# A change to a kernel

A Trainium2 kernel in raw Bass. Each change is traced through the code before it is run; then its result is given, and at the end why.

## The inputs

From the reference program:

~~~python
D_MODEL = 1024
BATCH = 1
SEQ = 256
DEPTH = 1
GRID_W = 64
CTX_LEN = 256
D_MIX = D_MODEL
D_FOURIER = D_MIX // 4
FOURIER_GROUPS = 4
D_FG = D_FOURIER // FOURIER_GROUPS
HEAD_DIM = 64
NA_HEADS = (D_MIX // 2) // HEAD_DIM
D_NA = NA_HEADS * HEAD_DIM
D_CONV = D_MIX - D_FOURIER - D_NA
CONV_WIDTH = 3
D_IN_PROJ = D_FOURIER + 3 * D_NA + 3 * D_CONV
NA_KH = 8
NA_KW = 16
NA_QB = 16
NA_KB = 32
N_GROUPS = 4
EXPERTS_PER_GROUP = 8
N_EXPERTS = N_GROUPS * EXPERTS_PER_GROUP
TOP_K = 2
D_EXPERT = 512
EPS = 1e-6
NEG_INF = -1e30
DEPTH_2 = 4
N_HEADS = D_MODEL // HEAD_DIM
SWA_KV_HEADS = max(1, N_HEADS // 8)
N_MIXERS = 3
SB_BLOCK = 128
MOBA_BLOCK = 256
MOBA_TOPK = 3
MOBA_QCHUNK = 16
SWA_WINDOW = 128
ROPE_THETA = 10000.0
D_FF = -(-8 * D_MODEL // (3 * 256)) * 256
_drawn_inputs = setup_inputs
def setup_inputs(seed=0):
    out = dict(first_inputs(seed))
    for name, value in second_inputs(seed + 1).items():
        if name != "x":
            out[name + "_2"] = value
    return out
def setup_inputs(seed=0):
    import zlib
    import numpy as np
    out = dict(_drawn_inputs(seed))
    spreads = {}
    factors = {'norm2': 2.68,
     'rpb': 8.0,
     'b_rg': 8.0,
     'b_re': 5.396,
     'norm_gain_2': 4.065,
     'moba_qk_gain_2': 8.0,
     'swa_qk_gain_2': 8.0,
     'swa_sinks_2': 200.0}
    for name, (base, spread) in spreads.items():
        noise = np.random.default_rng([zlib.crc32(name.encode()), seed]).standard_normal(out[name].shape)
        drawn = base * np.exp(spread * noise) if base else spread * noise
        out[name] = __import__('jax').numpy.asarray(drawn.astype(out[name].dtype))
    for name, factor in factors.items():
        out[name] = (out[name] * factor).astype(out[name].dtype)
    return out
~~~

## The kernel

This version passes the check below. Parts that the changes do not touch are left out, as marked.

~~~python
from contextlib import ExitStack
import numpy as np
import concourse.bass as bass
from concourse import mybir
F32 = mybir.dt.float32
F32R = mybir.dt.float32r
ALU = mybir.AluOpType
ACT = mybir.ActivationFunctionType
AX = mybir.AxisListType
P = 128
D = 1024
KT = D // P
T = 256
TT = T // P
HD = 64
# ... lines 16 to 30 left out
RING = 3
SLOT = 4096
# ... lines 33 to 46 left out
N_CONST = _at
# ... lines 48 to 63 left out
FIRST = {}
_at = 0
for _name, _n, _ in PHASES:
    FIRST[_name] = _at
    _at += _n
def build(nc, ins, out):
    layers = range(LAYERS)
    ctx = ExitStack()
    with ctx:
        offset = {}
# ... lines 74 to 80 left out
        const = sb("const_sb", [P, N_CONST])
# ... lines 82 to 85 left out
        xT = sb("xT", [P, KT, T])
        xsq = sb("xsq", [P, KT, T])
        xn = sb("xn", [P, KT, T])
        hT = sb("hT", [P, KT, T])
        rinv = sb("rinv", [P, T])
        mixT = sb("mixT", [P, KT, T])
        work = sb("work", [P, 3, 4 * 2 * T])
# ... lines 93 to 103 left out
        stat = sb("stat", [P, 8, 4])
# ... lines 105 to 115 left out
        bank = [ctx.enter_context(nc.psum_tensor(f"bank{i}", [P, 512], F32)) for i in range(8)]
        def cst(name, lo=0, n=None):
            a, b = CONST[name]
            return const[:, a + lo:(a + lo + n) if n else b]
# ... lines 120 to 123 left out
        prob = work[:, 1, :].rearrange("p (c n) -> p c n", c=4)
# ... lines 125 to 160 left out
        full = split_views(ring, xsq, xn, hT, mixT, work, qk, qn, qr, vv)
        part = split_views([as_parts(f"ring{s}", [P, SLOT]) for s in range(RING)],
# ... lines 163 to 172 left out
        part["xsq"], part["hT"], part["hid"] = tiles_at("xsq", KT), tiles_at("hT", KT), tiles_at("work", FT)
        part["hid_hi"] = [tiles_at(n, 2) for n in ("qk", "qn", "qr")] + [tiles_at(n, KT)[:, 2 * c:2 * c + 2, :] for n in ("xn", "hT") for c in range(4)]
        mix_hi, mix_lo = tiles_at("work", KT, 2 * KT * T), tiles_at("mixT", KT)
# ... lines 176 to 180 left out
        second_gu_hi = [nc.alloc_sbuf_tensor_at(f"second_gu_hi{f}", [P, KT, P], F32R, offset=offset["work"] + 4 * (2 * KT * T + f * KT * P))[:, :, :]
                        for f in range(2)]
        gained_hi, gained_lo = tiles_at("work", KT), tiles_at("work", KT, KT * T)
# ... lines 184 to 199 left out
        ctxT = ada_ring[1][:, KT * T:2 * KT * T].rearrange("p (k t) -> p k t", k=KT)
# ... lines 201 to 203 left out
        used = [sem(f"used{s}") for s in range(RING)]
# ... lines 205 to 215 left out
        sq_ready, ssq_done, ln_ms, rinv_ready, xn_ready, h_ready = (
            sem(n) for n in ("sq_ready", "ssq_done", "ln_ms", "rinv_ready", "xn_ready", "h_ready"))
        y_done, x_done = sem("y_done"), sem("x_done")
        pool_made, row_made, half_copied = (sem(n) for n in ("pool_made", "row_made", "half_copied"))
        mix_pe, mix_dve, dft_act = (sem(n) for n in ("mix_pe", "mix_dve", "dft_act"))
        na = {n: sem("na_" + n) for n in (
            "qk_proj", "qk_ready", "v_ready", "scores", "s_ready", "step", "m_ready", "e_ready", "p_ready",
            "t_done", "pt_act", "o_done", "q_landed", "k_landed", "q_used", "row_ready", "row_done", "vt_ready", "ada_ready")}
        sk = {n: sem("sb_" + n) for n in (
            "qk_ready", "v_ready", "scores", "zm_ready", "spread", "ln", "sp_ready", "sp_high", "sp_low", "suffix",
            "w_ready", "a_ready", "o_done", "o_ready")}
        sf = {n: sem("sf_" + n) for n in (
            "qk_proj", "squared", "ssum", "ln", "rinv", "qn_ready", "rope", "rot", "qr_ready", "v_ready", "scores",
            "s_ready", "mx", "m_ready", "sink_in", "e_ready", "rs", "p_ready", "t_done", "pt_act", "pt_dve",
            "o_done", "o_ready")}
# ... lines 231 to 239 left out
        attn_hi, attn_lo, o_low, piece_used = (sem(n) for n in ("attn_hi", "attn_lo", "o_low", "piece_used"))
        w_hi, w_lo, h_hi, h_lo, f_hi, f_lo, tile_done = (
            sem(n) for n in ("w_hi", "w_lo", "h_hi", "h_lo", "f_hi", "f_lo", "tile_done"))
# ... lines 243 to 247 left out
        def split_count(i, step, down=False):
            return (GU + KT) * i + (GU if down else 0) + step
        def wait_chunk(eng, n, r=0):
            eng.wait_ge(landed[n % RING], 16 * (n // RING + 1) + 16 * r)
        def wait_used(eng, n, r=0):
            eng.wait_ge(used[n % RING], n // RING + 1 + r)
# ... lines 254 to 271 left out
        def gu_hi(step, f):
            if step == 0:
                return first_gu_hi[f] if f < 2 else w_out_hi[f - 2]
            return second_gu_hi[f] if step == 1 and f < 2 else part["whi"][f]
        def down_hi(step, f):
# ... lines 277 to 283 stand in the diff
            with eng.If(fits == 1):
                packed()
                if rest:
                    rest()
            with eng.Else():
# ... lines 289 to 293 left out
                if last:
                    last()
# ... lines 296 to 315 left out
        FOURS = PAIRS // 2
# ... lines 317 to 356 left out
        def split_before(layer):
            return sum(KINDS[i] in SPLIT for i in range(layer))
        V_PIECES = 8
        PIECES = V_PIECES + 2 * PAIRS
        def piece_splits(layer):
            return 3 * NA_PAIRS + 8 + 8 * layer + PIECES * split_before(layer)
        def out_splits(layer):
            return piece_splits(layer) + PIECES * (KINDS[layer] in SPLIT)
        def split_norms(layer, ffn):
            return 2 * KT + 6 + KT * (2 * layer + split_before(layer + ffn))
        def piece_chunk(layer, p):
            return FIRST[f"v_{layer}"] + p // 4 if p < V_PIECES else FIRST[f"qk_{layer}"] + (p - V_PIECES) // 4
        def wait_piece_used(eng, layer, p):
            if p % 4 == 3:
                wait_used(eng, piece_chunk(layer, p))
            else:
                eng.wait_ge(piece_used, PIECES * 3 // 4 * split_before(layer) + p // 4 * 3 + p % 4 + 1)
# ... lines 374 to 379 stand in the diff
        ctx_tiles = nc.alloc_sbuf_tensor_at("ctx_parts", [P, 2, KT, T], F32R, offset=offset["ada_ring1"])
        x_parts, ctx_parts = (part["xsq"], part["hT"]), (ctx_tiles[:, 1, :, :], ctx_tiles[:, 0, :, :])
        vt = gact[0][:, :, :].rearrange("p a n -> p (a n)")
        def tiles_in(name, n):
            return nc.alloc_sbuf_tensor_at(name + "_tiles", [P, n, T], F32R, offset=offset[name])[:, :, :]
# ... lines 385 to 388 left out
        x_hi, x_lo = (t.rearrange("p k t -> p (k t)") for t in x_parts)
        out_hi = [[w_pair_hi[0].rearrange("p k n -> p (k n)"), w_pair_hi[1].rearrange("p k n -> p (k n)"),
                   w_pair_hi[2].rearrange("p k n -> p (k n)"), x_hi[:, 0:KT * P]],
                  [nc.alloc_sbuf_tensor_at("out_hi4", [P, KT * P], F32R, offset=offset["qk"])[:, :], x_lo[:, 0:KT * P],
                   nc.alloc_sbuf_tensor_at("out_hi5", [P, KT * P], F32R, offset=offset["gact1"])[:, :], x_lo[:, KT * P:2 * KT * P]]]
        @block.sync
        def _(sp):
# ... lines 396 to 402 left out
            for name, count, width in PHASES:
# ... lines 404 to 408 left out
                if name == "ada_head":
                    for step in range(count):
                        load(step, 0)
                        for dst, src, landed_in in between[step]:
                            sp.dma_start(dst, src).then_inc(landed_in, 16)
# ... lines 414 to 465 left out
        def _(pool):
# ... lines 467 to 484 left out
            pool.wait_ge(mix_pe, 3)
# ... lines 486 to 509 left out
                if i + 1 in layers:
                    for m in range(12 * (i + 1) + 1, 12 * (i + 2)):
                        chunk(m)
# ... lines 513 to 523 stand in the diff
                pe.wait_ge(sq_added, (KT - 2) * (e - 4))
                mm(b[:, 0:T], cst("ones"), xsq[:, 0, :], start=True, stop=False)
                if between:
                    between()
                pe.wait_ge(sq_ready, tiles_before(e) + KT)
# ... lines 529 to 534 stand in the diff
                    pe.wait_ge(sq_ready, KT * 3 + k + 1)
                    a = mm(bank[3][:, 0:T], cst("ones"), xsq[:, k, :], start=k == 0, stop=k == KT - 1)
                    b = mm(bank[2][:, 0:T], norm_sq[:, k, :], xsq[:, k, :], start=k == 0, stop=k == KT - 1)
                a.then_inc(ssq_done, 1)
                b.then_inc(ssq_done, 1)
            def project(dst, w, lo, h, ready=None):
                for k in range(KT):
                    if ready is not None:
                        pe.wait_ge(h_ready, ready + k + 1)
                    m = mm(dst, w[:, k, lo:lo + P], h[:, k, :], start=k == 0, stop=k == KT - 1)
                return m
            def rows(dst, w, lo, n, h, t0=0, t1=TT, ready=None):
                for t in range(t0, t1):
                    for k in range(KT):
                        if ready is not None and t == t0:
                            pe.wait_ge(h_ready, ready + k + 1)
                        m = mm(dst[:, t, :], h[:, k, t * P:(t + 1) * P], w[:, k, lo:lo + n], start=k == 0, stop=k == KT - 1)
                return m
            def split_product(dst, w, x, start, stop, shared=False):
                for a, b in ((0, 0), (0, 1), (1, 0)):
                    m = mm(dst, w[a], x[b], start=start and (a, b) == (0, 0), stop=stop and a == 1, skip_group_check=shared)
                return m
# ... lines 557 to 563 left out
            def chunk3(n, cols):
                return slot(n)[:, 0:KT * cols].rearrange("p (k n) -> p k n", k=KT)
# ... lines 566 to 637 left out
            def ada(n, dst, r=0):
                wait_chunk(pe, n, r)
                four_tiles(dst, c_wide, chunk3(n, 512)).then_inc(used[n % RING], 1)
# ... lines 641 to 672 left out
            for c in range(2):
                m = mm(bank[6 + c][:, :], cst("ones"), c_spread[:, 512 * c:512 * (c + 1)], start=True, stop=True)
            m.then_inc(na["row_done"], 1)
            n = FIRST["mix"]
            wait_chunk(pe, n)
            rows(bank[0][:, :].rearrange("p (t n) -> p t n", t=TT), chunk3(n, 512), 0, T, hT, ready=0).then_inc(mix_pe, 1)
# ... lines 679 to 693 stand in the diff
            for c in range(2):
                for t in range(TT):
                    m = mm(bank[4 + c][:, :], f3[:, t, c * P:(c + 1) * P], cst("dft", t * 2 * T, 2 * T), start=t == 0, stop=t == TT - 1)
            m.then_inc(mix_pe, 1)
            n0 = FIRST["na"]
            def pair_project(dst, x, j, tokens, ready=None):
                pe.wait_ge(attn_lo, 3 * j + x + 1)
                lo = w_pair_lo[x].rearrange("p (k n) -> p k n", k=KT)
                for k in range(KT):
                    if ready is not None:
# ... lines 704 to 717 stand in the diff
                for k in range(2):
                    m = mm(bank[4 + f][:, 0:T], wf[:, k, f * P:(f + 1) * P], prob[:, k, 0:T], start=k == 0, stop=k == 1)
            m.then_inc(mix_pe, 1)
            pe.wait_ge(mix_dve, 1)
            def na_pair(j, first, last):
                if not first and not last:
                    pair_project(bank[0][:, 0:T], 0, j, x_parts).then_inc(na["q_used"], 1)
                    pair_project(bank[0][:, T:2 * T], 1, j, x_parts)
                    pair_project(bank[2][:, 0:T], 1, j, ctx_parts).then_inc(na["qk_proj"], 1)
                if not last:
                    if not first:
                        pe.wait_ge(na["v_ready"], j)
                    pair_project(bank[1][:, 0:T], 2, j, x_parts)
                if last:
# ... lines 732 to 739 stand in the diff
                    m.then_inc(na["t_done"], 1)
                if not last:
                    pair_project(bank[1][:, T:2 * T], 2, j, ctx_parts).then_inc(used[n0 % RING], 1)
                if last:
                    pe.wait_ge(na["v_ready"], j)
# ... lines 745 to 747 left out
                if not first:
                    pe.wait_ge(na["pt_act"], j)
                    pe.wait_ge(na["v_ready"], j)
# ... lines 751 to 774 left out
            for d in range(KT):
# ... lines 776 to 778 left out
                elif d % 4 == 3:
                    m.then_inc(used[(FIRST["out_0"] + d // 4) % RING], 1)
# ... lines 781 to 866 left out
            def expert(e, h, p):
                pe.wait_ge(comb_sel, e + 1)
                mm(bank[3][:, 0:T], cst("ones")[0:E, :], comb_e[:, 0:T], start=True, stop=True).then_inc(comb_bc, 1)
                w_gu = [expert_chunk(c, h, p).rearrange("p (k n) -> p k n", k=4) for c in range(2)]
# ... lines 871 to 888 left out
            def turn_comb():
                pe.wait_ge(comb_made, 1)
                for b in range(4, 8):
                    mm(bank[b][:, :], cst("ones"), qr[:, :], start=True, stop=False, skip_group_check=True)
                for t in range(TT):
                    m = nc.tensor.transpose(bank[0][0:E, t * P:(t + 1) * P], comb[:, t, :], cst("ident"))
                m.then_inc(comb_turned, 1)
                pe.wait_ge(comb_ready, 1)
# ... lines 897 to 907 stand in the diff
                            if k0 == 0:
                                wait_ada(pe, m)
                                pe.wait_ge(x_done, KT * (1 + 2 * i) + KT - 2)
                            r = four_tiles(group_bank("entry", 0), c2_wide, ada_buffer(m).rearrange("p (k n) -> p k n", k=KT), k0, k1)
                            if k1 == 4:
                                r.then_inc(ada_used, 1)
                        norm_of_sums(4 + 2 * i, lambda: entry_rows(0, 1), lambda: entry_rows(1, 4))
                    x0 = KT * (3 + i - split_before(i))
                    base = epoch(i)
                    def sb_values(c):
                        for kk in range(4):
# ... lines 919 to 921 left out
                            pe.wait_ge(attn_lo, piece_splits(i) + p + 1)
                            for k in range(2):
                                at = 2 * kk + k
                                if c == 0:
                                    pe.wait_ge(h_hi, split_norms(i, False) + at + 1)
# ... lines 927 to 930 left out
                                if c == 0:
                                    pe.wait_ge(h_lo, split_norms(i, False) + at + 1)
                                for t in range(TT):
                                    m = mm(bank[(1, 4)[c] + t][:, :], part["hT"][:, at, t * P:(t + 1) * P], hi[:, k, :], start=False, stop=at == KT - 1)
                            m.then_inc(piece_used if kk < 3 else used[piece_chunk(i, p) % RING], 1)
                    def sb_queries(j):
                        for f in range(2):
# ... lines 938 to 940 left out
                            pe.wait_ge(attn_lo, piece_splits(i) + p + 1)
# ... lines 942 to 944 left out
                            m.then_inc(piece_used if p % 4 < 3 else used[piece_chunk(i, p) % RING], 1)
                    def sb_output(j):
                        pe.wait_ge(sk["a_ready"], base + j + 1)
                        if j == 0:
                            pe.wait_ge(sk["v_ready"], 4 * (split_before(i) + 1))
# ... lines 950 to 956 left out
                        m.then_inc(sk["o_done"], 1)
                    def sb_suffix(j):
                        pe.wait_ge(sk["sp_low"], base + j + 1)
# ... lines 960 to 964 left out
                        m.then_inc(sk["suffix"], 1)
                    def sb_scores(j):
                        if j == 0:
                            pe.wait_ge(sk["v_ready"], 4 * (split_before(i) + 1))
                        else:
                            pe.wait_ge(sk["zm_ready"], base + j)
                        pe.wait_ge(sk["qk_ready"], base + j + 1)
# ... lines 972 to 975 left out
                        m.then_inc(sk["scores"], 1)
                    def sb():
# ... lines 978 to 996 left out
                        pe.wait_ge(sk["zm_ready"], base + PAIRS)
                        early = KT - 2 if i else 3
                        out_high(i, 0, 0, early)
                        sb_suffix(PAIRS - 1)
# ... lines 1001 to 1019 stand in the diff
                            m = mm(bank[2][:, x * T:(x + 1) * T], cst("bandones"), four_sq[:, f * T:(f + 1) * T], start=f == 0, stop=f == 1)
                        m.then_inc(sf["ssum"], 1)
                    def moba_scores(g):
                        pe.wait_ge(sf["qr_ready"], 2 * g + 2)
                        if g == 0:
                            pe.wait_ge(sk["v_ready"], 4 * (split_before(i) + 1))
# ... lines 1026 to 1033 left out
                    def moba_turn(j):
                        pe.wait_ge(sf["p_ready"], j + 1)
# ... lines 1036 to 1050 left out
                    def moba():
                        for c in range(2):
                            sb_values(c)
                        for f in range(2):
                            moba_project(0, 0, f)
                        for g in range(FOURS):
                            moba_project(g, 1, 0)
                            moba_square_sum(g, 0)
# ... lines 1059 to 1069 stand in the diff
                            if g < FOURS - 1:
                                moba_project(g + 1, 0, 1)
# ... lines 1072 to 1083 left out
                    def swa_keys():
# ... lines 1085 to 1088 left out
                        project(bank[0][:, T:2 * T], w, P, hT).then_inc(sw["k_proj"], 1)
                        rows(bank[1][:, 0:T].rearrange("p (t n) -> p t n", t=TT), w, 2 * P, P, hT).then_inc(used[n % RING], 1)
                        pe.wait_ge(sw["squared"], 1)
                        mm(bank[2][:, :], cst("headones"), xsq[:, 0:2, :], start=True, stop=True).then_inc(sf["ssum"], 1)
                    def swa_query(j, k0, k1):
# ... lines 1094 to 1099 left out
                        if k1 == KT:
                            m.then_inc(used[n % RING] if j % 4 == 3 else sf["qk_proj"], 1)
                    def swa_square_sum(j):
                        pe.wait_ge(sw["squared"], j + 2)
                        mm(bank[2][:, 0:T], cst("headones"), xsq[:, 0, :], start=True, stop=True).then_inc(sf["ssum"], 1)
                    def swa_rotate(j):
                        pe.wait_ge(sf["qn_ready"], 2 * base + j + 2)
# ... lines 1107 to 1131 left out
                    def swa():
                        swa_keys()
                        swa_query(0, 0, KT)
                        pe.wait_ge(sf["qn_ready"], 2 * base + 1)
# ... lines 1136 to 1138 left out
                        pe.wait_ge(sf["v_ready"], 1)
# ... lines 1140 to 1168 left out
                    elif KINDS[i] == "sb":
# ... lines 1170 to 1173 left out
                    n0 = FIRST[f"gu_{i}"]
                    def gate_up(step):
# ... lines 1176 to 1185 stand in the diff
                    def first_w(f, k):
                        return gu_hi(0, f)[:, k, :], part["w_gu"](n0, f)[:, k, :]
                    def shift_product():
                        for k in range(KT):
                            for half in range(2):
# ... lines 1191 to 1199 stand in the diff
                            pe.wait_ge(h_lo, split_norms(i, True) + k + 1)
# ... lines 1201 to 1207 stand in the diff
                                m = wide_product(bank[f], first_w(f, k), (part["xsq"][:, k, :], part["hT"][:, k, :]), k == 0, k == KT - 1)
                                if k == KT - 1:
                                    m.then_inc(tile_done if f < 3 else used[n0 % RING], 1)
# ... lines 1211 to 1215 left out
                    def down(step, r):
# ... lines 1217 to 1220 left out
                        for f in range(4):
# ... lines 1222 to 1225 left out
                            if step < KT - 1:
                                pe.wait_ge(w_hi, down_split(i, step, f) + 4 * RING * r)
# ... lines 1228 to 1232 left out
                            pe.wait_ge(w_lo, down_split(i, step, f) + 4 * RING * r)
# ... lines 1234 to 1239 left out
                            m.then_inc(tile_done if f < 3 else used[n % RING], 1)
# ... lines 1241 to 1244 left out
        def _(act):
            A = nc.scalar.activation
            def copy(o, i):
                return nc.scalar.copy(o, i)
# ... lines 1249 to 1252 left out
            def norm(e, src, ready, out_t, g, shift, between=None, high=None, early=None, middle=None, mods=2):
                for k in range(KT):
                    if k == KT - 2 and early:
                        early()
                    if ready:
                        act.wait_ge(ready[0], ready[1] + (k + 1) * ready[2])
                    A(xsq[:, k, :], src[:, k, :], ACT.Square).then_inc(sq_ready, 1)
                if between:
                    between()
                act.wait_ge(ssq_done, e + 1)
                A(lnms, norm_bank(e)[:, 0:T], ACT.Ln, scale=1.0 / D, bias=cst("eps")).then_inc(ln_ms, 1)
                act.wait_ge(ln_ms, e + 1)
                A(rinv[:, :], lnms, ACT.Exp, scale=-0.5).then_inc(rinv_ready, 1)
                act.wait_ge(mods_ready, mods)
                for k in range(KT):
                    act.wait_ge(xn_ready, tiles_before(e) + k + 1)
                    if k == 2 and middle:
                        middle()
                    if high is not None:
                        A(part["xsq"][:, k, :], xn[:, k, :], ACT.Identity, bias=shift(k)).then_inc(h_hi, 1)
                    else:
                        A(out_t[:, k, :], xn[:, k, :], ACT.Identity, scale=g(k), bias=shift(k)).then_inc(h_ready, 1)
# ... lines 1275 to 1288 left out
                copy(row_out(0), four_of(group_bank("entry", 0)))
            def gcol(i):
# ... lines 1291 to 1299 stand in the diff
                act.wait_ge(ln_ms, e + 1)
                A(rinv2[e], qn[:, T:2 * T], ACT.Exp, scale=-0.5).then_inc(rinv_ready, 1)
            def modulated(e, dst, g, shift):
                for k in range(KT):
# ... lines 1304 to 1315 stand in the diff
            modulated(1, hcT, gcol(1), scol(modc, 0))
            def cast_pair(j, x):
# ... lines 1318 to 1322 left out
            def cast_out(c, p):
                if c == 1:
                    wait_chunk(act, FIRST["out_0"] + 1)
                elif p == 2:
                    wait_chunk(act, FIRST["out_0"])
                elif p == 1:
                    act.wait_ge(na["k_landed"], 16 * (NA_PAIRS + 1))
# ... lines 1330 to 1337 stand in the diff
                act.wait_ge(h_ready, KT + k + 1)
                copy(ctx_parts[0][:, k, :], hcT[:, k, :]).then_inc(h_hi, 1)
            for x in range(2):
                cast_pair(0, x)
            act.wait_ge(mix_pe, 3)
# ... lines 1343 to 1345 left out
            act.wait_ge(mix_pe, 4)
            copy(prob[:, 0, 0:T], bank[6][:, 0:T])
            copy(prob[:, 1, 0:T], bank[7][:, 0:T]).then_inc(dft_act, 1)
            act.wait_ge(mix_pe, 5)
            copy(mixT[:, 0, :], bank[4][:, 0:T])
            copy(mixT[:, 1, :], bank[5][:, 0:T]).then_inc(dft_act, 1)
            def na_pair(j, first, last):
# ... lines 1353 to 1359 left out
                if j == 2:
                    copy(first_hi, mixT[:, 0:2, :]).then_inc(h_hi, 1)
                    act.wait_ge(mix_dve, 1)
                    copy(conv_hi, mixT[:, 6:8, :]).then_inc(h_hi, 1)
                if last:
                    cast_out(0, 2)
                    cast_out(1, 0)
                if not first:
                    act.wait_ge(na["m_ready"], j)
                    for c in range(4):
                        m = A(prob[:, c, :], soft[:, c, :], ACT.Exp, bias=stat[:, 1, c:c + 1], accum_out=stat[:, 2, c:c + 1])
# ... lines 1371 to 1377 stand in the diff
                    cast_out(1, 1)
                if not last:
                    act.wait_ge(na["qk_proj"], j + 1)
# ... lines 1381 to 1403 left out
                if not first:
# ... lines 1405 to 1407 left out
                    copy(mixed_hi[1 + j], bank[3][:, 0:T]).then_inc(h_hi, 1)
# ... lines 1409 to 1776 left out
        def _(dve):
# ... lines 1778 to 1799 left out
                    V.scalar_tensor_tensor(part["hT"][:, k, :], xn[:, k, :], mod[:, shift + k:shift + k + 1], part["xsq"][:, k, :].bitcast(F32),
                                           ALU.add, ALU.subtract).then_inc(h_lo, 1)
# ... lines 1802 to 1819 left out
            def add_squares(e, k0, k1):
                for k in range(k0, k1):
                    dve.wait_ge(sq_ready, tiles_before(e) + k + 1)
                    if k > 1:
                        dve.wait_ge(sq_added, (KT - 2) * (e - 5) + k - 1)
                    V.tensor_tensor(xsq[:, 0, :], xsq[:, 0, :], xsq[:, k, :], ALU.add).then_inc(sq_added, 1)
            def normalise_in(e, src):
                dve.wait_ge(rinv_ready, e + 1)
                for k in range(KT):
                    if e == 1:
                        dve.wait_ge(h_ready, k + 1)
                    V.tensor_tensor(xn[:, k, :], src[:, k, :], rinv2[e], ALU.mult).then_inc(xn_ready, 1)
# ... lines 1832 to 1835 left out
            for n in range(N_HEAD):
                if n == 2:
                    normalise_in(0, xT)
# ... lines 1839 to 1847 left out
            V.scalar_tensor_tensor(gain[:, 0, :], mod[:, KT:2 * KT], 1.0, vc("norm1"), ALU.add, ALU.mult)
            V.scalar_tensor_tensor(gain[:, 1, :], modc[:, KT:2 * KT], 1.0, vc("norm1"), ALU.add, ALU.mult).then_inc(mods_ready, 1)
# ... lines 1850 to 1855 stand in the diff
                V.tensor_tensor(w_pair_lo[x], w_pair[x], w_pair_hi[x].rearrange("p k n -> p (k n)").bitcast(F32), ALU.subtract).then_inc(attn_lo, 1)
            for k in range(KT):
# ... lines 1858 to 1868 stand in the diff
            for f in range(2):
                tap = [vc("w_conv", 3 * f + t, 1) for t in range(3)]
# ... lines 1871 to 1873 left out
            V.tensor_tensor(mixT[:, 6:8, :], cv[:, :, :], bank[1][:, :].rearrange("p (t n) -> p t n", t=2), ALU.mult).then_inc(mix_dve, 1)
            def low_out(c, step):
                p = OUT_PIECES[step]
                dve.wait_ge(attn_hi, 3 * NA_PAIRS + 4 * c + step + 1)
                V.tensor_tensor(part["w_piece"](FIRST["out_0"] + c, p), full["w_piece"](FIRST["out_0"] + c, p), out_hi[c][p].bitcast(F32),
                                ALU.subtract).then_inc(attn_lo, 1)
            def low_mixed(j):
                if j == 2:
                    for k, hi, done in ((0, first_hi, 2), (6, conv_hi, 3)):
                        dve.wait_ge(h_hi, 2 * KT + done)
                        V.tensor_tensor(mix_lo[:, k:k + 2, :], mixT[:, k:k + 2, :], hi.bitcast(F32), ALU.subtract).then_inc(h_lo, 1)
                dve.wait_ge(h_hi, 2 * KT + j + (2 if j > 1 else 0))
                V.tensor_tensor(mix_lo[:, 1 + j, :], bank[3][:, 0:T], mixed_hi[1 + j].bitcast(F32), ALU.subtract).then_inc(h_lo, 1)
            def row_softmax_in(k, j):
                dve.wait_ge(na["step"], 2 * j - 1)
                V.tensor_scalar(stat[:, 1, :], stat[:, 0, :], -1.0, None, ALU.mult).then_inc(k["m_ready"], 1)
            def ada_dots(j, q0, q1):
                for q in range(q0, q1):
# ... lines 1892 to 1896 left out
                    if q % 4 == 3:
                        m.then_inc(used[n % RING], 1)
            def na_pair(j, first, last):
                if not first:
# ... lines 1901 to 1906 left out
                    V.tensor_reduce(stat[:, 0, :], soft[:, :, :], AX.X, ALU.max).then_inc(na["step"], 1)
                    row_softmax_in(na, j)
                if last:
                    low_out(0, 3)
                    low_out(1, 0)
                if not last:
                    low_pair(j, 2)
                    ada_dots(j, 0, 2)
# ... lines 1915 to 1920 stand in the diff
                        low_pair(j + 1, 0)
                    else:
# ... lines 1923 to 1932 left out
                    V.tensor_copy(vv[:, :, :], bank[1][:, :].rearrange("p (t n) -> p t n", t=4)).then_inc(na["v_ready"], 1)
# ... lines 1934 to 2114 left out
            for i in layers:
# ... lines 2116 to 2123 left out
                    V.tensor_tensor(part["w_gu"](n, f), full["w_gu"](n, f), w_out_hi[f][:, :, :].bitcast(F32),
                                    ALU.subtract).then_inc(attn_lo, 1)
# ... lines 2126 to 2131 left out
                        V.tensor_copy(vv_all[:, t, 512 * c:512 * (c + 1)], bank[(1, 4)[c] + t][:, :]).then_inc(sk["v_ready"], 1)
# ... lines 2133 to 2293 left out
                def swa():
# ... lines 2295 to 2303 left out
                    V.tensor_copy(vv[:, 0:2, :], bank[1][:, 0:T].rearrange("p (t n) -> p t n", t=TT)).then_inc(sf["v_ready"], 1)
# ... lines 2305 to 2334 left out
                elif KINDS[i] == "sb":
# ... lines 2336 to 2338 left out
                def gained_low(k):
                    dve.wait_ge(h_hi, split_norms(i, True) + k + 1)
                    V.scalar_tensor_tensor(gained_lo[:, k, :], xT[:, k, :], gain[:, 2, k:k + 1], gained_hi[:, k, :].bitcast(F32),
                                           ALU.mult, ALU.subtract).then_inc(h_lo, 1)
                def split(step, r, f, down=False):
                    n = FIRST[f"down_{i}" if down else f"gu_{i}"] + step
                    if down:
# ... lines 2346 to 2352 stand in the diff
                    dve.wait_ge(half_copied, halves_copied(i, step, f))
                    V.tensor_tensor(gu_sums(step, f), bank[f][:, 0:T], gu_sums(step, f), ALU.add).then_inc(gu_sum, 1)
# ... lines 2355 to 2367 left out
                def scale_gate():
                    dve.wait_ge(tile_done, 3 * split_count(i, 0) + 1)
# ... lines 2370 to 2379 left out
                dve.wait_ge(h_hi, split_norms(i, True) + 1)
# ... lines 2381 to 2452 left out
def constants():
# ... lines 2454 to 2485 left out
    norm = 1.0 / np.sqrt(T * HD)
# ... lines 2487 to 2573 left out
~~~

## The check

Each version is built for the chip and then run in the instruction-level simulator with its race detector on. The run must end, and the outputs must be finite and agree with the reference within bounds. A version can fail by a data race, a semaphore race, a deadlock, NaN or inf, wrong values, a read of memory that it has not written, or a refusal by the build. The simulator fills memory that was never written with NaN and refuses most reads of bytes that still belong to an earlier tile. The race detector takes semaphore waits and drains, with what follows from them, as order. Queue order serves between TensorE's matmuls and transposes, except in the row-tile case below; on another engine it does not order a compute instruction's write after an earlier compute instruction's read, whatever the distance. It also counts as data races, when nothing orders them, two engines on one PSUM bank and 32-partition quadrant, reads included; two matmuls from different row tiles of one tiling mode into one bank and quadrant; and two Pool instructions in which different Q7 cores both read or both write the same 16 partitions, the cores being counted from each operand's start partition. A wait on an engine's compute instruction covers its earlier compute instructions. Most reads of SBUF or PSUM bytes last written under another tensor's name are refused, padding included.

## Change 1, to the kernel above

~~~diff
--- before.py
+++ after.py
@@ -277,7 +277,7 @@
             return first_down_hi if (step, f) == (0, 0) else part["whd"][f]
         DOWN_ORDER = (0, 2, 3, 1)
         def down_split(i, step, f):
-            return 4 * split_count(i, step, True) + (DOWN_ORDER.index(f) if step == 0 else f) + 1
+            return MIX_SPLITS + 4 * split_count(i, step, True) + (DOWN_ORDER.index(f) if step == 0 else f) + 1
         def moe_branches(eng, expert, packed, before=None, last=None, rest=None):
             eng.wait_ge(win_ready, 1)
             fits = eng.value_load(win[0:1, 0:1], min_val=0, max_val=1)
@@ -374,6 +374,9 @@
         def epoch(layer):
             kind = KINDS[layer] == "sb"
             return PAIRS * sum((KINDS[i] == "sb") == kind for i in range(layer))
+        mix_w_hi = [nc.alloc_sbuf_tensor_at(f"mix_w_hi{f}", [P, KT, P], F32R, offset=offset["work"] + 4 * f * KT * P)[:, :, :] for f in range(4)]
+        ctx_sq = mixT
+        MIX_SPLITS = 4
         w_pair = [full["w_piece"](FIRST["na"], x) for x in range(3)]
         w_pair_lo = [part["w_piece"](FIRST["na"], x) for x in range(3)]
         w_pair_hi = [part["whi"][0], part["whi"][1], w_out_hi[0]]
@@ -513,11 +516,11 @@
         @block.tensor
         def _(pe):
             mm = nc.tensor.matmul
-            def norm(e):
+            def norm(e, sq=xsq):
                 b = norm_bank(e)
                 for k in range(KT):
                     pe.wait_ge(sq_ready, tiles_before(e) + k + 1)
-                    m = mm(b[:, 0:T], cst("ones"), xsq[:, k, :], start=k == 0, stop=k == KT - 1)
+                    m = mm(b[:, 0:T], cst("ones"), sq[:, k, :], start=k == 0, stop=k == KT - 1)
                 m.then_inc(ssq_done, 1)
             def norm_of_sums(e, between=None, behind=None):
                 b = norm_bank(e)
@@ -529,6 +532,9 @@
                 mm(b[:, 0:T], cst("ones"), xsq[:, KT - 1, :], start=False, stop=True).then_inc(ssq_done, 1)
                 if behind:
                     behind()
+            def idle_products(n, dst):
+                for _ in range(n):
+                    mm(dst, cst("ones"), const[:, 0:T], start=True, stop=True)
             def norm_twice():
                 pe.wait_ge(pool_made, 2)
                 for k in range(KT):
@@ -679,15 +685,21 @@
             project(bank[1][:, 0:T], chunk3(n, 512), 256, hT)
             project(bank[1][:, T:2 * T], chunk3(n, 512), 384, hT).then_inc(used[n % RING], 1)
             pe.wait_ge(ln_ms, 1)
-            norm(1)
+            norm(1, ctx_sq)
             n += 1
-            wait_chunk(pe, n)
+            def mix_product(dst, f):
+                pe.wait_ge(w_lo, f + 1)
+                for k in range(KT):
+                    if f == 0:
+                        pe.wait_ge(h_lo, k + 1)
+                    m = split_product(dst, (mix_w_hi[f][:, k, :], part["w_gu"](n, f)[:, k, :]), (x_parts[0][:, k, :], x_parts[1][:, k, :]), k == 0, k == KT - 1)
+                return m
             pe.wait_ge(mods_ready, 1)
-            project(bank[2][:, 0:T], chunk3(n, 512), 0, hT)
-            project(bank[2][:, T:2 * T], chunk3(n, 512), 128, hT).then_inc(mix_pe, 1)
+            mix_product(bank[2][:, 0:T], 0)
+            mix_product(bank[2][:, T:2 * T], 1).then_inc(mix_pe, 1)
             pe.wait_ge(rinv_ready, 2)
-            project(bank[3][:, 0:T], chunk3(n, 512), 256, hT)
-            project(bank[3][:, T:2 * T], chunk3(n, 512), 384, hT).then_inc(used[n % RING], 1)
+            mix_product(bank[3][:, 0:T], 2)
+            mix_product(bank[3][:, T:2 * T], 3).then_inc(used[n % RING], 1)
             pe.wait_ge(dft_act, 1)
             pe.wait_ge(rest_loaded, 16)
             f3 = qr[:, :].rearrange("p (t n) -> p t n", t=TT)
@@ -704,14 +716,14 @@
                         pe.wait_ge(h_lo, ready + k + 1)
                     m = split_product(dst, (w_pair_hi[x][:, k, :], lo[:, k, :]), tuple(t[:, k, :] for t in tokens), k == 0, k == KT - 1)
                 return m
-            pair_project(bank[0][:, 0:T], 0, 0, x_parts, KT).then_inc(na["q_used"], 1)
+            pair_project(bank[0][:, 0:T], 0, 0, x_parts).then_inc(na["q_used"], 1)
             pair_project(bank[0][:, T:2 * T], 1, 0, x_parts)
             pe.wait_ge(dft_act, 3)
             for c in range(2):
                 mm(bank[6 + c][:, 0:T], cst("cd"), soft[:, c, 0:T], start=True, stop=False)
                 m = mm(bank[6 + c][:, 0:T], cst("sd"), soft[:, c, T:2 * T], start=False, stop=True)
             m.then_inc(mix_pe, 1)
-            pair_project(bank[2][:, 0:T], 1, 0, ctx_parts).then_inc(na["qk_proj"], 1)
+            pair_project(bank[2][:, 0:T], 1, 0, ctx_parts, KT).then_inc(na["qk_proj"], 1)
             pe.wait_ge(dft_act, 4)
             pe.wait_ge(side_loaded, 32)
             for f in range(2):
@@ -732,8 +744,10 @@
                     for steps_of in ((0, 6), (6, KT - 1)):
                         for d in range(4):
                             mix_out(d, *steps_of)
+                if last:
+                    idle_products(3, bank[3][:, T:2 * T])
                 if not first:
-                    pe.wait_ge(na["p_ready"], j)
+                    pe.wait_ge(na["p_ready"], j + last)
                     for c in range(4):
                         for kt in range(4):
                             m = nc.tensor.transpose(bank[4 + c][:, kt * P:(kt + 1) * P], prob[:, c, kt * P:(kt + 1) * P], cst("ident"))
@@ -897,11 +911,13 @@
             gather(0)
             pe.wait_ge(rows_ready, N_HEAD + 2)
             def rest():
+                idle_products(5, bank[0][:, T:2 * T])
                 norm_twice()
                 for i in layers:
                     if i == 0:
                         pe.wait_ge(ada_taken, 1)
                         group_rows(1, "attn", 0, 1)
+                        idle_products(4, bank[0][:, T:2 * T])
                     else:
                         def entry_rows(k0, k1):
                             m = chunks_of(paired(i))[0]
@@ -1001,19 +1017,21 @@
                         out_high(i, 0, early, KT - 1)
                         out_low(i, 0, 0, KT - 1)
                         sb_output(PAIRS - 1)
-                    def moba_project(g, x, f):
+                    def moba_project(g, x, f, k0=0, k1=KT):
                         p = V_PIECES + 4 * g + 2 * x + f
                         hi = piece_hi[p % 3].rearrange("p (k n) -> p k n", k=KT)
                         lo = part["w_piece"](piece_chunk(i, p), p % 4).rearrange("p (k n) -> p k n", k=KT)
-                        pe.wait_ge(attn_lo, piece_splits(i) + p + 1)
-                        if f == 0 and g > 0:
-                            pe.wait_ge(sf["qn_ready"], 4 * (g - 1) + 2 * x + 2)
-                        elif f == 0 and x == 1:
-                            pe.wait_ge(sk["v_ready"], 4 * split_before(i) + 2)
-                        for k in range(KT):
+                        if k0 == 0:
+                            pe.wait_ge(attn_lo, piece_splits(i) + p + 1)
+                            if f == 0 and g > 0:
+                                pe.wait_ge(sf["qn_ready"], 4 * (g - 1) + 2 * x + 2)
+                            elif f == 0 and x == 1:
+                                pe.wait_ge(sk["v_ready"], 4 * split_before(i) + 2)
+                        for k in range(k0, k1):
                             m = split_product(bank[x][:, f * T:(f + 1) * T], (hi[:, k, :], lo[:, k, :]),
                                               (part["xsq"][:, k, :], part["hT"][:, k, :]), k == 0, k == KT - 1)
-                        m.then_inc(piece_used if p % 4 < 3 else used[piece_chunk(i, p) % RING], 1)
+                        if k1 == KT:
+                            m.then_inc(piece_used if p % 4 < 3 else used[piece_chunk(i, p) % RING], 1)
                     def moba_square_sum(g, x):
                         pe.wait_ge(sf["squared"], 2 * g + x + 1)
                         for f in range(2):
@@ -1059,11 +1077,11 @@
                             moba_project(g, 1, 1)
                             if g > 0:
                                 moba_turn(2 * g - 2)
-                            else:
-                                moba_project(1, 0, 0)
+                            if g < FOURS - 1:
+                                moba_project(g + 1, 0, 0, 0, KT // 2)
                             moba_square_sum(g, 1)
-                            if 0 < g < FOURS - 1:
-                                moba_project(g + 1, 0, 0)
+                            if g < FOURS - 1:
+                                moba_project(g + 1, 0, 0, KT // 2, KT)
                             if g > 0:
                                 moba_output(2 * g - 2)
                                 moba_turn(2 * g - 1)
@@ -1176,10 +1194,10 @@
                         n = n0 + step
                         for f in range(4):
                             pe.wait_ge(gu_sum, 4 * (GU * i + step - 1) + f + 1)
-                            pe.wait_ge(w_hi, 4 * split_count(i, step) + f + 1)
+                            pe.wait_ge(w_hi, MIX_SPLITS + 4 * split_count(i, step) + f + 1)
                             for k in range(KT):
                                 high_product(bank[f], gu_hi(step, f)[:, k, :], (part["xsq"][:, k, :], part["hT"][:, k, :]), k == 0)
-                            pe.wait_ge(w_lo, 4 * split_count(i, step) + f + 1)
+                            pe.wait_ge(w_lo, MIX_SPLITS + 4 * split_count(i, step) + f + 1)
                             for k in range(KT):
                                 m = low_product(bank[f], part["w_gu"](n, f)[:, k, :], (part["xsq"][:, k, :], part["hT"][:, k, :]), k == KT - 1)
                             m.then_inc(tile_done if f < 3 else used[n % RING], 1)
@@ -1191,9 +1209,9 @@
                                 mm(bank[0][:, 0:2], first_w(0, k)[half], shift_parts[:, k, :], start=(k, half) == (0, 0), stop=(k, half) == (KT - 1, 1))
                     def gained_gate():
                         pe.wait_ge(x_done, KT * (2 + 2 * i) + 5)
-                        pe.wait_ge(w_lo, 4 * split_count(i, 0) + 1)
+                        pe.wait_ge(w_lo, MIX_SPLITS + 4 * split_count(i, 0) + 1)
                         for k in range(KT):
-                            if k == KT // 2:
+                            if k == KT // 2 + 1:
                                 norm_of_sums(5 + 2 * i)
                             if k == KT - 1:
                                 shift_product()
@@ -1201,7 +1219,7 @@
                             m = split_product(bank[5][:, 0:T], first_w(0, k), (gained_hi[:, k, :], gained_lo[:, k, :]), k == 0, k == KT - 1, True)
                         m.then_inc(tile_done, 1)
                     def first_gate_up():
-                        pe.wait_ge(w_lo, 4 * split_count(i, 0) + 4)
+                        pe.wait_ge(w_lo, MIX_SPLITS + 4 * split_count(i, 0) + 4)
                         for k in range(KT):
                             pe.wait_ge(h_lo, split_norms(i, True) + KT + k + 1)
                             for f in range(1, 4):
@@ -1291,9 +1309,9 @@
                 return lambda k: gain[:, i, k:k + 1]
             def scol(t, lo):
                 return lambda k: t[:, lo + k:lo + k + 1]
-            def squares(src):
+            def squares(src, sq):
                 for k in range(KT):
-                    A(xsq[:, k, :], src[:, k, :], ACT.Square).then_inc(sq_ready, 1)
+                    A(sq[:, k, :], src[:, k, :], ACT.Square).then_inc(sq_ready, 1)
             def inverse(e):
                 act.wait_ge(ssq_done, e + 1)
                 A(qn[:, T:2 * T], bank[3][:, 0:T], ACT.Ln, scale=1.0 / D, bias=cst("eps")).then_inc(ln_ms, 1)
@@ -1304,12 +1322,18 @@
                     act.wait_ge(xn_ready, KT * e + k + 1)
                     A(dst[:, k, :], xn[:, k, :], ACT.Identity, scale=g(k), bias=shift(k)).then_inc(h_ready, 1)
             act.wait_ge(const_loaded, 32)
-            squares(xT)
+            squares(xT, xsq)
             inverse(0)
             act.wait_ge(mods_ready, 1)
             modulated(0, hT, gcol(0), scol(mod, 0))
+            for k in range(KT):
+                copy(x_parts[0][:, k, :], hT[:, k, :]).then_inc(h_hi, 1)
+            n = FIRST["mix"] + 1
+            wait_chunk(act, n)
+            for f in range(4):
+                copy(mix_w_hi[f], full["w_gu"](n, f)).then_inc(w_hi, 1)
             act.wait_ge(ctx_loaded, 16)
-            squares(ctxT)
+            squares(ctxT, ctx_sq)
             act.wait_ge(mix_pe, 1)
             copy(qr[:, :], bank[0][:, :]).then_inc(dft_act, 1)
             inverse(1)
@@ -1330,8 +1354,6 @@
                 else:
                     act.wait_ge(na["q_landed"], 16 * (NA_PAIRS + 2))
                 copy(out_hi[c][p], full["w_piece"](FIRST["out_0"] + c, p)).then_inc(attn_hi, 1)
-            for k in range(KT):
-                copy(x_parts[0][:, k, :], hT[:, k, :]).then_inc(h_hi, 1)
             act.wait_ge(mix_pe, 2)
             copy(gact[0][:, :, :], bank[2][:, :].rearrange("p (t n) -> p t n", t=2)).then_inc(dft_act, 1)
             for k in range(KT):
@@ -1371,7 +1393,7 @@
                     m.then_inc(na["e_ready"], 1)
                     act.wait_ge(na["step"], 2 * j)
                     act.wait_ge(na["e_ready"], j)
-                    for c in range(4):
+                    for c in range(2 if last else 4):
                         m = A(prob[:, c, :], prob[:, c, :], ACT.Copy, scale=stat[:, 3, c:c + 1])
                     m.then_inc(na["p_ready"], 1)
                 if last:
@@ -1850,6 +1872,14 @@
             dve.wait_ge(na["row_done"], 1)
             for c in range(2):
                 V.tensor_copy(c_row[:, 512 * c:512 * (c + 1)], bank[6 + c][:, :])
+            n = FIRST["mix"] + 1
+            for f in range(4):
+                dve.wait_ge(w_hi, f + 1)
+                V.tensor_tensor(part["w_gu"](n, f), full["w_gu"](n, f), mix_w_hi[f].bitcast(F32), ALU.subtract).then_inc(w_lo, 1)
+            wait_used(dve, FIRST["mix"])
+            for k in range(KT):
+                dve.wait_ge(h_hi, k + 1)
+                V.tensor_tensor(x_parts[1][:, k, :], hT[:, k, :], x_parts[0][:, k, :].bitcast(F32), ALU.subtract).then_inc(h_lo, 1)
             normalise_in(1, ctxT)
             def low_pair(j, x):
                 dve.wait_ge(attn_hi, 3 * j + x + 1)
@@ -1858,11 +1888,8 @@
                 dve.wait_ge(h_hi, KT + k + 1)
                 V.tensor_tensor(ctx_parts[1][:, k, :], hcT[:, k, :], ctx_parts[0][:, k, :].bitcast(F32), ALU.subtract).then_inc(h_lo, 1)
             low_pair(0, 0)
-            n = FIRST["mix"] + 1
-            wait_used(dve, n)
-            for k in range(KT):
-                V.tensor_tensor(x_parts[1][:, k, :], hT[:, k, :], x_parts[0][:, k, :].bitcast(F32), ALU.subtract).then_inc(h_lo, 1)
             low_pair(0, 1)
+            wait_used(dve, FIRST["mix"] + 1)
             dve.wait_ge(dft_act, 2)
             ch, cv = gact[1], gact[2]
             then(V.tensor_tensor(ch[:, :, :], gact[0][:, :, :], bank[3][:, :].rearrange("p (t n) -> p t n", t=2), ALU.mult), "mods")
@@ -1915,6 +1942,11 @@
                 if not first:
                     dve.wait_ge(na["e_ready"], j)
                     V.reciprocal(stat[:, 3, :], stat[:, 2, :]).then_inc(na["step"], 1)
+                if last:
+                    dve.wait_ge(na["step"], 2 * j)
+                    for c in range(2, 4):
+                        m = V.tensor_scalar(prob[:, c, :], prob[:, c, :], stat[:, 3, c:c + 1], None, ALU.mult)
+                    m.then_inc(na["p_ready"], 1)
                 if not last:
                     ada_dots(j, 2, 4)
                     if j + 1 < NA_PAIRS:
@@ -2346,7 +2378,7 @@
                         dve.wait_ge(w_hi, down_split(i, step, f) + 4 * RING * r)
                         m = V.tensor_tensor(part["w_down"](n, f), full["w_down"](n, f), down_hi(step, f).bitcast(F32), ALU.subtract)
                     else:
-                        dve.wait_ge(w_hi, 4 * split_count(i, step) + f + 1 + 4 * RING * r)
+                        dve.wait_ge(w_hi, MIX_SPLITS + 4 * split_count(i, step) + f + 1 + 4 * RING * r)
                         m = V.tensor_tensor(part["w_gu"](n, f), full["w_gu"](n, f), gu_hi(step, f).bitcast(F32), ALU.subtract)
                     m.then_inc(w_lo, 1)
                 def add_half(step, f):
~~~

### Trace

1. The hunks, in order.
 - `down_split`, `gate_up`, `gained_gate`, `first_gate_up` and the DVE `split` get `MIX_SPLITS` = 4 added to `w_hi`/`w_lo` thresholds.
 - New names: `mix_w_hi[0..3]` over `work`, and `ctx_sq = mixT`.
 - PE `norm(e, sq)` reads a chosen buffer. `idle_products` writes `bank[3][:, T:2 * T]` and `bank[0][:, T:2 * T]`.
 - The second mix chunk becomes `mix_product`, into banks 2 and 3.
 - The `ready` argument `KT` moves from the first `x_parts` product to the `ctx_parts` product.
 - The last `na_pair` waits for `p_ready` at `j + last`. The ACT/DVE scaling of `prob` is split 2 + 2.
 - `moba_project` is cut in two halves around the square sum. `norm_of_sums` moves one k later.
 - ACT: `squares(src, sq)`; the copies into `x_parts[0]` move up to directly after `modulated(0, ...)`; four weight copies are added.
 - DVE: four weight low parts are added, and eight `x_parts[1]` low parts move, before `normalise_in(1, ctxT)`.

2. `MIX_SPLITS`. ACT increments `w_hi` four times and DVE increments `w_lo` four times in the mix phase. The printed later waits go up by 4: `down_split` for down, and the explicit sum in `gate_up`, `gained_gate`, `first_gate_up` and `split`. `MIX_SPLITS` is bound before any call of `down_split`. Whether ACT waits on these semaphores between lines 1409 and 1776 is left out.

3. `mix_w_hi` placement. Each tile is KT * P = 1024 words, 4 KiB, so the four cover words 0 to 4095 of `work`, that is `work[:, 0, :]` and `work[:, 1, :]`. `prob` is `work[:, 1, :]`. Could ACT's `copy(prob[:, 0, 0:T], bank[6][:, 0:T])` overwrite `mix_w_hi[2]` while PE reads it? That copy stands behind `act.wait_ge(mix_pe, 4)`. The `mix_pe` increments are: rows 1, `mix_product` of f = 1 gives 2, the DFT gives 3, the cd/sd products give 4. TensorE completes matmuls in order, so 3 already covers f = 2 and 3. DVE's reads of `mix_w_hi` come before `w_lo` 4, which PE awaited. Closed. Users of `work` before this phase are in omitted lines.

4. `ctx_sq = mixT`. ACT writes under the name `mixT` and PE reads it in `norm(1, ctx_sq)` after `sq_ready`. The later write `copy(mixT[:, 0, :], ...)` is behind `mix_pe` 5, and DVE's `mixT[:, 6:8, :]` is behind `dft_act` 2, itself behind `mix_pe` 2. Closed.

5. Progress in the mix phase. PE does rows and projects, `ln_ms` 1, `norm(1)`, then waits for `w_lo` 1. DVE needs `w_hi` 1 to 4 from ACT, which stand before ACT's waits on `mix_pe` and `ssq_done` 2. Then DVE takes `wait_used(dve, FIRST["mix"])`, given by PE before `norm(1)`, and `h_hi` 1 to 8. PE then gets `h_lo` 1 to 8. `rinv_ready` 2 needs only `norm(1)`. No cycle appears.

6. Writes into `xsq` and `hT` under the part names. `x_parts[0]` overwrites `xsq`, which PE read in `norm(0)`. `inverse(0)` waits for `ssq_done` 1 first. `x_parts[1]` overwrites `hT`: PE's mix chunk 0 reads are closed by `wait_used`, ACT's copy reads by `dve.wait_ge(h_hi, k + 1)`. Closed.

7. The read of `hT` by the moved copies. The printed, consecutive ACT lines are `modulated(0, hT, gcol(0), scol(mod, 0))` and then `copy(x_parts[0][:, k, :], hT[:, k, :]).then_inc(h_hi, 1)`. `modulated` writes `hT[:, k, :]` on ACT and increments `h_ready`. Is there a wait on `h_ready`, or on anything that follows from it, before the copy?
 - Before the loop ACT has waited on `const_loaded`, `ssq_done` 1, `ln_ms` 1, `mods_ready` 1 and `xn_ready` 1 to 8.
 - `xn_ready` 1 to 8 comes from `normalise_in(0, xT)`, whose `h_ready` wait applies only for `e == 1`. None of these follows from a write of `hT`.
 - First trip: copy 0 reads `hT[:, 0, :]`, written eight ACT instructions earlier. Last trip: copy 7 reads `hT[:, 7, :]`, also eight instructions earlier, since `modulated` ends with k = 7. No wait that orders the two stands between.
 - Before the change these copies stood after `act.wait_ge(mix_pe, 1)`. PE's `rows(..., ready=0)` waits for `h_ready` 1 to 8 before that increment, so the order existed transitively. The move puts the copies before that wait and adds none.
 - Does the ACT queue itself serve? The check names waits and drains as order, and queue order only between TensorE instructions. The Trainium skill's Vector page reports a same-engine read after write returning stale data without a semaphore, including a ScalarE accumulator output read by the next op; it also says one intervening op removed this on DVE, so on silicon a distance of eight may be harmless.
 - The same kernel keeps `act.wait_ge(h_ready, KT + k + 1)` before the equal copy from `hcT`, and `act.wait_ge(ln_ms, e + 1)` between its own Ln and Exp.
 This is an unordered write and read of `hT` on ACT, at the earliest place where the changed data path runs.

8. `h_lo`/`h_hi` counts. `h_hi` 1 to 8 are x, 9 to 16 context: DVE waits `KT + k + 1` for context. `h_lo` 1 to 8 are now x, 9 to 16 context. `pair_project(..., x_parts)` needs 1 to 8, already awaited in `mix_product` f = 0; the `ctx_parts` product waits from `KT + 1`. Correct.

9. Last `na_pair`. With four pairs, `p_ready` holds 3 after j = 3. At j = 4 ACT and DVE each add 1, and PE waits for 5, which needs both. DVE waits for `e_ready` 4 and its own `step` 8 before scaling `prob[:, 2:4, :]`; ACT scales 0 and 1. The bytes are disjoint and the scalar is `[P, 1]`. Closed.

10. `idle_products`. It reads constants and writes halves of banks 3 and 0 with `start=True`, which by the Trainium skill's PSUM page clears the bits of the whole bank. An open sum there would be lost, and a concurrent reader would collide. At the last `na_pair`, `mix_out` steps 0 to 6 precede it, but its body and waits are omitted, as are the banks of `group_rows` and of the expert tail. Undecided, not counted.

11. `moba_project` halves. k 0 to 3 and 4 to 7 go to the same region of bank 0, with `start` at k = 0 and `stop` at k = 7. Between them `moba_square_sum` writes bank 2. The increment comes only with `k1 == KT`. For g = 0 and middle g, project g + 1 is issued once; the last g skips it. Closed.

12. Weighing. Counts, progress and the split of `prob` hold. The printed fault is step 7: ACT's copies read `hT` with no wait after ACT's own writes, on every schedule and early in the run. The doubt is whether eight instructions on one engine satisfy the detector. The forecast is a data race on `hT`.

Verdict before the run: it fails with a data race (chance of passing: 42 in 100).

### Result

The version failed with a data race.

~~~text
RaceCondition: Single-core race (core 0)
READ(hT) without proper synchronization with prior op WRITE(hT) which is Activation instruction #13, but this READ is only synchronized with Activation instructions through #12.
Prior Instruction I-20570 : ACT Activation wait:S[xn_ready]>=1 out=[dt.float32@hT_set:[[2048, 128], [1, 256]]] in=[dt.float32@xn_set:[[2048, 128], [1, 256]], dt.float32@mod_set:[[48, 128], [1, 1]], dt.float32@gain_set:[[24, 128], [1, 1]], 0] func=ActivationFunctionType.Identity  update:S[h_ready]++1
Current Instruction I-20585 : ACT TensorCopy out=[dt.float32r@acts_65_set:[[18296, 128], [1, 256]]] in=[dt.float32@hT_set:[[2048, 128], [1, 256]]]  update:S[h_hi]++1
~~~

## Trying a fix

Step 7 found this fault. The READ is `copy(x_parts[0][:, 0, :], hT[:, 0, :])`, I-20585; the WRITE is `modulated`'s first trip, I-20570, Activation instruction #13. ACT's order reaches only #12. The repair supplies a wait on `h_ready`, which that write raises, before each moved copy.

~~~diff
--- before.py
+++ after.py
@@ -1328,4 +1328,5 @@
             modulated(0, hT, gcol(0), scol(mod, 0))
             for k in range(KT):
+                act.wait_ge(h_ready, k + 1)
                 copy(x_parts[0][:, k, :], hT[:, k, :]).then_inc(h_hi, 1)
             n = FIRST["mix"] + 1
~~~

The k-th write of `hT` raises `h_ready` to k + 1, so each copy now follows the write it reads. All eight increments stand earlier in ACT's queue, so the wait cannot block for ever and no count moves. The later copies from `hcT` already wait from `KT + 1`. The remaining risk is a second fault hidden behind this one: `idle_products` into banks 0 and 3, or earlier users of `work` in left-out lines. Chance of passing: 80 in 100.

The patched version passed the check.

The run confirms that a wait on `h_ready` before each moved copy clears the message and leaves no second fault that the check reports; the patched version was not run on a chip. The patch cures the fault with the order needed: copy k waits for the writes up to k. It keeps the copies early. The other hunks passed together, not tested alone.

## Why change 1 failed

The deciding rule is the check's: waits and drains give order, and between two compute instructions it grants queue order only on TensorE, except for two matmuls from different row tiles of one tiling mode into one bank and quadrant. Before the change the copies had their order through PE, by `act.wait_ge(mix_pe, 1)`. Whether a chip would be harmed is unclear: the Trainium skill's Vector page measured stale same-engine reads between consecutive instructions and none with one intervening DVE op, which does not settle a distance of eight on ScalarE.

The trace in hindsight. The forecast was right. Step 7 decided it: it found the missing wait, named the old protection through PE, and set out the distance honestly. The open doubt of step 12, "whether eight instructions on one engine satisfy the detector", is settled: they do not. Step 10 named a possible second fault in `idle_products` and left it undecided because the neighbouring code is omitted; the patched version keeps those products and passes, which settles it only for the simulator and the paths that this run executed. Steps 2 and 3 also left omitted ACT waits and earlier users of `work` open; the pass covers them in the same limited sense.

To carry over. When an instruction is moved earlier on its own engine, list the waits it used to stand behind, including ones that ordered it through another engine. Then check that a wait or drain that orders the read after the write, directly or through another engine, still stands before the read.
